# A change to a kernel

A Trainium2 kernel in raw Bass. Each change is traced through the code before it is run; then its result is given, and at the end why.

## The inputs

From the reference program:

~~~python
D_MODEL = 1024
BATCH = 1
SEQ = 512
DEPTH = 1
CHUNK = 64
N_PREV_CHUNKS = 8
BAND_CHUNKS = N_PREV_CHUNKS + 1
N_HEADS = 16
HEAD_DIM = 64
D_ATTN = N_HEADS * HEAD_DIM
D_CONV = D_MODEL
CONV_WIDTH = 3
MAX_REL = 256
D_FF = 4 * D_MODEL
N_BRANCHES = 2
EPS = 1e-6
NEG_INF = -1e30
DEPTH_2 = 2
F32 = jnp.float32
N_MIXERS = 4
GRID_W = 64
MEM_LEN = 256
NORM_EPS = 1e-6
ATT_HEADS = 16
ATT_KV_HEADS = 4
ATT_HEAD_DIM = D_MODEL // ATT_HEADS
ATT_Q_W = ATT_HEADS * ATT_HEAD_DIM
ATT_KV_W = ATT_KV_HEADS * ATT_HEAD_DIM
ROPE_THETA = 10000.0
WINDOW = 128
ATT_BLOCK = 128
NA_ROWS_MAX = 8
NA_COLS = 16
NA_QCOLS = 16
NA_KCOLS = NA_QCOLS + NA_COLS
X_HEADS = 4
X_HEAD_DIM = 128
X_W = X_HEADS * X_HEAD_DIM
HG_KEY_DIM = 128
HG_HEADS = D_MODEL // HG_KEY_DIM
HG_VAL_DIM = D_MODEL // HG_HEADS
HG_W = HG_HEADS * HG_KEY_DIM
HG_CHUNK = 16
SSM_INNER = 2 * D_MODEL
SSM_HEAD_DIM = 64
SSM_HEADS = SSM_INNER // SSM_HEAD_DIM
SSM_GROUPS = 8
SSM_HEADS_PER_GROUP = SSM_HEADS // SSM_GROUPS
def setup_inputs(seed=0):
    out = dict(first_inputs(seed))
    for name, value in second_inputs(seed + 1).items():
        if name != "x":
            out[name + "_2"] = value
    return out
def setup_inputs(seed=0):
    import zlib
    import numpy as np
    out = dict(_drawn_inputs(seed))
    spreads = {}
    factors = {'q_norm_g': 8.0,
     'k_norm_g': 8.0,
     'conv_b': 4.901,
     'b_gate': 8.0,
     'mem_norm_g_2': 4.602,
     'a_sink_2': 8.0,
     'b_lb_logits_2': 60.632,
     'ffn_conv_b_2': 4.283,
     'b_norm_g_2': 8.0}
    for name, (base, spread) in spreads.items():
        noise = np.random.default_rng([zlib.crc32(name.encode()), seed]).standard_normal(out[name].shape)
        drawn = base * np.exp(spread * noise) if base else spread * noise
        out[name] = jnp.asarray(drawn.astype(out[name].dtype))
    for name, factor in factors.items():
        out[name] = (out[name] * factor).astype(out[name].dtype)
    return out
~~~

## The kernel

This version passes the check below. Parts that the changes do not touch are left out, as marked.

~~~python
from contextlib import ExitStack
import numpy as np
import concourse.bass as bass
from concourse import mybir
F32 = mybir.dt.float32
F32R = mybir.dt.float32r
ALU = mybir.AluOpType
ACT = mybir.ActivationFunctionType
P = 128
T = 512
D = 1024
DT = D // P
BLOCKS = T // P
# ... lines 14 to 16 left out
RING = 6
SLOT_TILES = 8
# ... lines 19 to 23 left out
P_BUFS = AHEAD + 2
# ... lines 25 to 32 left out
LEAD = {"qkv", "up0", "memkv", "a_in", "a_out", "ffn_in0", "b_in", "b_out", "ffn_in1"}
STAGES = [
# ... lines 35 to 37 left out
    ("b_in", 44, 8), ("b_out", 8, 12), ("ffn_in1", 2 * FF2, 8), ("ffn_out1", 8, FF2),
# ... lines 39 to 41 left out
for _name, _n in [
    ("norm1_g", 8), ("norm2_g", 8), ("q_g", 1), ("k_g", 1), ("conv_w", 24), ("conv_b", 8), ("b_gate", 16),
    ("norm_g", 64), ("mem_g", 8), ("lb_logits", 32), ("b_norm_g", 8), ("ffn_w", 2 * 3 * FF2), ("ffn_b", 2 * FF2),
    ("sink", 16),
# ... lines 46 to 63 left out
class Stage:
    def __init__(self, name, cbs, kt, first_slot, first_cb, prev):
        self.name, self.cbs, self.kt = name, cbs, kt
        self.first_slot, self.first_cb, self.prev = first_slot, first_cb, prev
        self.slots = cbs * kt // SLOT_TILES
        self.lead = name in LEAD
        self.free = None
    def made(self, c):
        if self.lead and c < BANKS:
            return self.first_slot + BANKS * self.kt // SLOT_TILES
        if self.kt % SLOT_TILES == 0:
            return c * (self.kt // SLOT_TILES) + self.first_slot + self.kt // SLOT_TILES
        return self.first_slot + ((c + 1) * self.kt - 1) // SLOT_TILES + 1
# ... lines 77 to 90 left out
def f32(ap):
    return ap.bitcast(F32)
# ... lines 93 to 98 left out
class Unit:
    def __init__(self, q, k, width, bias, scale, sink, v, out_part, out_cols, last, dst, heads_bias=None):
        self.q, self.k, self.width, self.bias, self.scale, self.sink = q, k, width, bias, scale, sink
        self.v, self.out_part, self.out_cols, self.last, self.dst = v, out_part, out_cols, last, dst
        self.heads_bias = heads_bias
def build(nc, stream, x_in, mem_in, consts_in, rope_in, params_in, masks_in, ext_in, out):
    stages = {}
    slot = cb = 0
    prev = None
    for name, cbs, kt in STAGES:
        prev = stages[name] = Stage(name, cbs, kt, slot, cb, prev)
        slot += prev.slots
        cb += cbs
        assert prev.cbs % BANKS == 0
    n_slots = slot
    assert n_slots % RING == 0
    with ExitStack() as ctx:
        def sem(name):
            return ctx.enter_context(nc.semaphore(name))
        KB = 1024
        base = (nc.sbuf_base + 63) // 64 * 64
        def sb(name, shape, offset, dtype=F32):
            return nc.alloc_sbuf_tensor_at(name, [P] + list(shape), dtype, offset=base + offset)
        w_raw = sb("w_raw", [RING, D], 0)
        w_lo = sb("w_lo", [RING, SLOT_TILES, P], 0, F32R)
        w_hi = sb("w_hi", [RING, SLOT_TILES, P], 24 * KB, F32R)
# ... lines 125 to 149 left out
        def ar(name, shape, kb, dtype=F32):
            return sb(name, shape, arena + int(kb * KB), dtype)
        square = ar("square", [2, T], 70)
        rms = ar("rms", [T], 74)
# ... lines 154 to 165 left out
        probs = ar("probs", [P_BUFS, T], 82)
# ... lines 167 to 182 left out
        probs2 = ar("probs2", [P_BUFS, T], 56)
# ... lines 184 to 220 left out
        loaded = [sem(f"loaded{i}") for i in range(RING)]
        bias_in = [sem(f"bias_in{i}") for i in range(2)]
        zero_made = sem("zero_made")
        hi_made = sem("hi_made")
        split_made = sem("split_made")
        slot_done = sem("slot_done")
# ... lines 227 to 256 left out
        pt_made = sem("pt_made")
# ... lines 258 to 283 left out
        units1, units_win, units_x = [], [], [[], []]
        for h in range(HEADS):
            off = HEAD_DIM * (h % 2)
            for t in range(BLOCKS):
                units1.append(Unit(
                    q=qk[off:off + HEAD_DIM, h // 2, t * P:(t + 1) * P], k=qk[off:off + HEAD_DIM, DT + h // 2, 0:(t + 1) * P],
                    width=(t + 1) * P, bias=toeplitz[:, h % 2, T - (t + 1) * P:T], scale=1.0, sink=None,
# ... lines 291 to 294 left out
            for t in range(BLOCKS):
                lo, hi = max(0, t - 1), min(BLOCKS, t + 2)
                m = CONST_COLS["win_mask"] + (lo - t + 1) * P
                units_win.append(Unit(
                    q=q_win[off:off + HEAD_DIM, h // 2, t * P:(t + 1) * P], k=k_win[off:off + HEAD_DIM, kv // 2, lo * P:hi * P],
                    width=(hi - lo) * P, bias=consts[:, m:m + (hi - lo) * P], scale=1.0, sink=(param("sink", h), small["neg_sink"][:, h:h + 1]),
                    v=[v_win[:, b, kv * HEAD_DIM:(kv + 1) * HEAD_DIM] for b in range(lo, hi)],
                    out_part=off, out_cols=(t * P, (t + 1) * P), last=h % 2 == 1 and t == BLOCKS - 1,
                    dst=o2[:, h // 2, :]))
        for layer in range(2):
            for h in range(X_HEADS):
                for t in range(BLOCKS):
                    units_x[layer].append(Unit(
                        q=xq[:, h, t * P:(t + 1) * P], k=mem_k[layer][:, h, :], width=MEM, bias=small["zero"][:].to_broadcast([P, MEM]),
                        scale=float(P) ** -0.5, sink=None, v=[mem_v[layer][:, b, h * P:(h + 1) * P] for b in range(MEM // P)],
                        out_part=0, out_cols=(t * P, (t + 1) * P), last=t == BLOCKS - 1,
                        dst=o2[:, h + (0 if layer else DT), :]))
        CONV_TILES = stages["conv"].cbs * DT // len(units1)
# ... lines 313 to 315 left out
        MEM_INPUT = xq_turn(stages["a_in"].cbs - 1)
# ... lines 317 to 321 left out
        X_FIRST = len(units_win)
        B_IN_TILES = 3
        HEAD_TILES = [0, 8, 16, 26, 36, 40]
        b_in_turn = lambda j: ((j + 1) * DT - 1) // B_IN_TILES
        def conv_slots(i):
            return stages["conv"].first_slot + CONV_TILES * i // SLOT_TILES
        def win_slots(i):
# ... lines 329 to 332 left out
            return stages["a_in"].first_slot + (xq_tiles + mem_tiles + out_tiles) // SLOT_TILES
        def b_in_slots(i):
            return stages["b_in"].first_slot + (X_HEADS * DT + min(B_IN_TILES * (i + 1), 5 * DT)) // SLOT_TILES
        block = ctx.enter_context(nc.Block())
        @block.sync
        def _(sp):
            sp.dma_start(w_raw[:, 0, :], stream[0]).then_inc(loaded[0], 16)
            sp.dma_start(params[:], params_in).then_inc(params_loaded, 16)
            for i in range(X_PARTS):
                part = slice(i * DT // X_PARTS, (i + 1) * DT // X_PARTS)
                sp.dma_start(x_res[:, part, :], x_in[:, part, :]).then_inc(x_loaded[i], 16)
            sp.dma_start(w_raw[:, 1, :], stream[1]).then_inc(loaded[1], 16)
            sp.dma_start(consts[:], consts_in).then_inc(small_in, 16)
            for s in range(2, RING):
                sp.dma_start(w_raw[:, s, :], stream[s]).then_inc(loaded[s], 16)
            sp.dma_start(masks_f32[:], masks_in).then_inc(masks_loaded, 16)
            with sp.Fori(1, n_slots // RING, 1) as it:
                for s in range(RING):
                    sp.wait_ge(slot_done, it * RING + (s + 1 - RING))
                    sp.dma_start(w_raw[:, s, :], stream[bass.ds(it * RING + s, 1)].rearrange("a p n -> p (a n)"))\
                        .then_inc(loaded[s], 16)
            for i in range(0, DT, 2):
                sp.wait_ge(x_ready, 3 * DT + i + 2)
                sp.dma_start(out[:, i:i + 2, :], x_res[:, i:i + 2, :]).then_inc(stored, 16)
# ... lines 357 to 375 stand in the diff
                n_ = min(upto - nxt, upto if c == cbs else min(2, c - nxt))
                plan[c] = list(range(nxt, nxt + n_))
                nxt += n_
            return plan
        @block.tensor
        def _(pe):
            n = {"sq": 0, "y": 0, "rms": 0, "v": 0, "unit": 0, "o": 0, "h": 0}
            t_free = []
            def take_t(sem_, value):
                if t_free:
                    pe.wait_ge(*t_free[0])
                t_free[:] = [(sem_, value)]
            def three_passes(st, ps, s, t, x_hi, x_lo, k, cols):
                hi, lo = w_hi[:, s, t, :], w_lo[:, s, t, :]
                nc.tensor.matmul(ps, hi, x_hi[:, k, 0:cols], start=(k == 0), stop=False)
                nc.tensor.matmul(ps, hi, x_lo[:, k, 0:cols], start=False, stop=False)
                mm = nc.tensor.matmul(ps, lo, x_hi[:, k, 0:cols], start=False, stop=(k == st.kt - 1))
                if t == SLOT_TILES - 1:
                    mm.then_inc(slot_done, 1)
# ... lines 395 to 400 left out
            def products(st, c, x_hi, x_lo, ready=None):
                bank_free(st, c)
                for k in range(st.kt):
                    tile = c * st.kt + k
                    if tile % SLOT_TILES == 0:
                        pe.wait_ge(split_made, st.first_slot + tile // SLOT_TILES + 1)
                    if ready is not None:
                        ready(k)
                    three_passes(st, acc[st.bank(c)][:], (st.first_slot + tile // SLOT_TILES) % RING,
                                 tile % SLOT_TILES, x_hi, x_lo, k, T)
            def lead_step(st, k, x_hi, x_lo, cols=T):
                for c in range(BANKS):
# ... lines 413 to 415 left out
                    if tile % SLOT_TILES == 0:
                        pe.wait_ge(split_made, st.first_slot + tile // SLOT_TILES + 1)
                    three_passes(st, acc[st.bank(c)][:, 0:cols], (st.first_slot + tile // SLOT_TILES) % RING,
# ... lines 419 to 425 left out
            def block_tiles(st, first, end, x_hi, x_lo, cols=T):
                for tile in range(first, end):
# ... lines 428 to 430 left out
                    if tile % SLOT_TILES == 0:
                        pe.wait_ge(split_made, st.first_slot + tile // SLOT_TILES + 1)
                    three_passes(st, acc[st.bank(c)][:, 0:cols], (st.first_slot + tile // SLOT_TILES) % RING,
# ... lines 434 to 446 left out
            def sum_square(i, tiles, ones, cols=T, sq=square):
                if i == 0:
                    n["rms"] += 1
                    take_t(rms_ready, n["rms"])
# ... lines 451 to 469 left out
            def attention(units, p, p_t, also):
                u0 = n["unit"]
                def scores(i):
                    if i >= len(units):
                        return
                    u = units[i]
                    if u0 + i >= 2:
                        pe.wait_ge(s_used, u0 + i - 1)
                    nc.tensor.matmul(ps_s[(u0 + i) % 2][:, 0:u.width], u.q, u.k, start=True, stop=True).then_inc(s_ready, 1)
                def turn(i):
                    u = units[i]
                    take_t(pt_ready, u0 + i + 1)
                    pe.wait_ge(pn_ready, u0 + i + 1)
                    src = p[:, (u0 + i) % P_BUFS, :]
                    for b in range(u.width // P):
                        mm = nc.tensor.transpose(ps_t[:, b * P:(b + 1) * P], src[:, b * P:(b + 1) * P], const("ident"))
                    mm.then_inc(pt_made, 1)
                def weigh(i):
                    u = units[i]
                    if n["o"]:
                        pe.wait_ge(o_taken, n["o"])
                    pe.wait_ge(pt_ready, u0 + i + 1)
                    rows = u.v[0].shape[1]
                    for b in range(u.width // P):
                        mm = nc.tensor.matmul(ps_o[u.out_part:u.out_part + rows, u.out_cols[0]:u.out_cols[1]], u.v[b],
                                              p_t[:, (u0 + i) % 2, b * P:(b + 1) * P],
                                              start=(b == 0), stop=(b == u.width // P - 1))
                    mm.then_inc(pv_done, 1)
                    if u.last:
                        n["o"] += 1
                for i in range(AHEAD + 1):
                    scores(i)
                for i in range(len(units)):
                    scores(i + AHEAD + 1)
                    turn(i)
                    if i:
                        weigh(i - 1)
                    for work in also.get(i, []):
                        work()
                weigh(len(units) - 1)
                n["unit"] += len(units)
# ... lines 511 to 528 left out
            attention(units1, probs, probs_t, {
                i: [lambda i=i: block_tiles(conv_st, CONV_TILES * i, CONV_TILES * (i + 1), h_hi, h_lo)] for i in range(len(units1))})
# ... lines 531 to 543 left out
            def post_norm():
                n["rms"] += 1
                n["y"] += 1
                take_t(rms_ready, n["rms"])
# ... lines 548 to 588 left out
            also = {i: [] for i in range(len(units_win) + len(units_x[0]))}
            first_xq, end_xq = XQ_FIRST * DT, st.cbs * DT
            for i, a in enumerate(range(first_xq, end_xq, XQ_TILES)):
                also[i].append(lambda a=a: block_tiles(st, a, min(a + XQ_TILES, end_xq), h_hi, h_lo))
            also[MEM_SUMS].append(mem_sums)
            for k in range(DT):
                also[MEM_LEAD[k]].append(lambda k=k: mem_lead(k))
            for c in range(BANKS, mem_st.cbs):
                if c % 8 >= 4:
                    also[mem_turn(c) + 1].append(lambda c=c: transpose_v(mem_st, c, normed[:, c % 2, :], MEM // P))
            for i in range((mem_st.cbs - BANKS) * DT // MEM_TILES):
                first = BANKS * DT + MEM_TILES * i
                also[MEM_FIRST + i].append(lambda first=first: block_tiles(mem_st, first, first + MEM_TILES, h_hi, h_lo, MEM))
# ... lines 602 to 604 left out
            also[X_FIRST - AHEAD - 2].append(mem_ready)
# ... lines 606 to 609 left out
            for k, turn_ in enumerate(A_OUT_TURNS):
                also[X_FIRST + turn_].append(lambda k=k: out_lead(k))
            n["h"] += DT
            attention(units_win + units_x[0], probs2, probs2_t, also)
# ... lines 614 to 621 left out
            def head_in(h, j):
                if h < HG_HEADS:
                    first = (X_HEADS + 5 * h) * DT
                    block_tiles(st, first + HEAD_TILES[j], first + HEAD_TILES[j + 1], h_hi, h_lo)
                else:
                    out_lead(2 * j)
                    out_lead(2 * j + 1)
            def out_lead(k):
                pe.wait_ge(o_ready, DT + 12 + k + 1)
                lead_step(stages["b_out"], k, o_hi3, o_lo2)
# ... lines 632 to 634 left out
            attention(units_x[1], probs2, probs2_t, {
                i: [lambda a=a: block_tiles(st, first + a, first + min(a + B_IN_TILES, 5 * DT), h_hi, h_lo)]
                for i, a in enumerate(range(B_IN_TILES, 5 * DT, B_IN_TILES))})
            def head_scores(h, part):
# ... lines 639 to 656 left out
                if part == 0:
                    if h:
                        pe.wait_ge(hg_chain, h)
                    else:
                        pe.wait_ge(s_used, n["unit"])
# ... lines 662 to 704 left out
            for h in range(HG_HEADS):
                head_in(h + 1, 0)
                if h:
                    head_updates(h - 1, 1)
                head_in(h + 1, 1)
# ... lines 710 to 712 left out
                head_in(h + 1, 2)
                if h:
                    sum_square(0, 1, const("ones"), sq=ffn_tmp[:, 0:1, :])
                else:
                    head_in(1, 3)
                    head_in(1, 4)
                head_scores(h, 0)
                head_keys(h, 0)
                if h:
                    head_in(h + 1, 3)
                head_scores(h, 1)
                head_keys(h, 1)
                if h:
                    head_in(h + 1, 4)
# ... lines 727 to 733 left out
            mixer_out(stages["b_out"], o_hi3)
            conv_mlp(1)
        @block.scalar
        def _(act):
            n = {"sq": 0, "y": 0, "rms": 0, "unit": 0, "slot": 0}
            def split_to(upto):
                for slot in range(n["slot"], min(upto, n_slots)):
                    s = slot % RING
                    act.wait_ge(loaded[s], 16 * (slot // RING + 1))
                    nc.scalar.activation(w_hi[:, s, :, :].rearrange("p t n -> p (t n)"), w_raw[:, s, :], ACT.Copy).then_inc(hi_made, 1)
                    n["slot"] = slot + 1
            def ahead(done):
                split_to(done + RING - 2)
# ... lines 747 to 752 left out
            def post_norm(st, sq=square):
                for i in range(DT):
                    ahead(st.made(i))
# ... lines 756 to 762 left out
                    else:
                        act.wait_ge(slot_done, st.made(i))
# ... lines 765 to 768 left out
            def root(sums, scale, eps, cols=T, dst=rms, summed=sq_used):
                act.wait_ge(summed, sums)
                if n["rms"]:
                    act.wait_ge(rms_used, n["rms"])
                nc.scalar.activation(dst[:, 0:cols], ps_t[:, 0:cols], ACT.Sqrt, scale=scale, bias=eps).then_inc(rms_ready, 1)
                n["rms"] += 1
            def norm(src, sem_, first, cols=T, sq=square, after=None, then=0):
                for i in range(DT):
                    if after is not None:
                        ahead(after.made(i) if i < 2 else then - 3)
                    act.wait_ge(sem_, first + i + 1)
                    squared(src[:, i, 0:cols], cols, sq)
                ahead(then)
                root(n["sq"], 1.0 / D, small["eps_d"][:], cols)
            def attention(units, p, p_t, slots, also):
                u0 = n["unit"]
                def exps(i):
                    if i >= len(units):
                        return
                    u, b = units[i], (u0 + i) % P_BUFS
                    act.wait_ge(s_used, u0 + i + 1)
                    nc.scalar.activation(p[:, b, 0:u.width], p[:, b, 0:u.width], ACT.Exp, scale=-1.0,
                                         bias=small["neg_max"][:, b:b + 1],
                                         accum_out=small["row_sum"][:, b:b + 1]).then_inc(p_ready, 1)
                    if u.sink is not None:
                        nc.scalar.activation(small["sink_exp"][:, b:b + 1], u.sink[0], ACT.Exp,
                                             bias=small["neg_max"][:, b:b + 1]).then_inc(sink_ready, 1)
                    if u.heads_bias is not None and i >= BLOCKS:
                        load_bias(i + BLOCKS)
                def take(i):
                    u, b = units[i], (u0 + i) % 2
                    act.wait_ge(pt_made, u0 + i + 1)
                    if u0 + i >= 2:
                        act.wait_ge(pv_done, u0 + i - 1)
                    nc.scalar.activation(p_t[:, b, 0:u.width], ps_t[:, 0:u.width], ACT.Copy).then_inc(pt_ready, 1)
                def load_bias(i):
                    if i >= len(units) or not units[i].heads_bias[1]:
                        return
                    h = units[i].heads_bias[0]
                    if h >= 2:
                        act.wait_ge(s_used, u0 + i - BLOCKS)
                    act.dma_start(toeplitz[:, h % 2, :], ext_in[h]).then_inc(bias_in[h % 2], 16)
                if units[0].heads_bias is not None:
                    load_bias(0)
                    load_bias(BLOCKS)
                ahead(slots(0))
                for i in range(AHEAD):
                    exps(i)
                for i in range(len(units)):
                    ahead(slots(i))
                    take(i)
                    exps(i + AHEAD)
                    if i in also:
                        also[i]()
                n["unit"] += len(units)
            split_to(1)
            act.wait_ge(setup_done, 1)
            for i in range(DT):
                split_to(i // 2)
# ... lines 828 to 831 left out
            for c in range(2 * DT + 1):
                if c < 2 * DT:
                    ahead(st.made(c))
# ... lines 835 to 840 left out
            attention(units1, probs, probs_t, conv_slots, {})
            for c in range(2 * DT):
                ahead(stages["gate"].made(c))
# ... lines 844 to 846 left out
            norm(x_res, stages["out"].free, 0, after=stages["out"], then=stages["up0"].first_slot + 3)
# ... lines 848 to 850 left out
            def gelus(layer):
                for i in range(FF2):
                    ahead(stages[f"ffn_in{layer}"].made(2 * i))
# ... lines 854 to 856 left out
            norm(x_res, stages["down1"].free, 0, after=stages["down1"], then=stages["a_in"].first_slot + 3)
# ... lines 858 to 861 left out
            also = {MEM_INPUT + 1 + i // 2: lambda i=i: mem_squares([i, i + 1]) for i in range(0, DT, 2)}
            also[MEM_SUMS] = lambda: root(n["sq"], 1.0 / D, small["eps_d"][:], MEM)
            attention(units_win + units_x[0], probs2, probs2_t, win_slots, also)
            post_norm(stages["a_out"])
            norm(x_res, x_ready, 0, then=stages["ffn_in0"].first_slot + 3)
            gelus(0)
            post_norm(stages["ffn_out0"], sq=ffn_tmp)
            norm(x_res, x_ready, DT, then=stages["b_in"].first_slot + 3)
            attention(units_x[1], probs2, probs2_t, b_in_slots, {})
            st = stages["b_in"]
            v0 = DT + 8 + 2
            def head_act(h, j, func, done):
                if 0 <= h < HG_HEADS:
                    ahead(st.made(X_HEADS + 5 * h + j))
                    act.wait_ge(st.free, X_HEADS + 5 * h + j + 1)
                    t_ = hg_in[h % 2][:, j, :]
                    nc.scalar.activation(t_, t_, func).then_inc(done, 1)
            def head_in(h):
                for j in (2, 3):
                    head_act(h, j, ACT.Sigmoid, hg_sig)
                head_act(h, 0, ACT.Silu, hg_silu_q)
                head_act(h - 1, 4, ACT.Silu, hg_silu_g)
# ... lines 884 to 893 left out
            head_in(0)
            for h in range(HG_HEADS):
                at = st.first_slot + X_HEADS + 5 * (h + 1)
# ... lines 897 to 911 left out
                ahead(at + 2)
# ... lines 913 to 916 left out
                ahead(at + 3)
                if h:
                    head_root()
                head_keys(h, 0)
                head_in(h + 1)
                ahead(at + 4)
                head_keys(h, 1)
            ahead(at + 5)
            head_square(HG_HEADS - 1)
            head_root()
            post_norm(stages["b_out"])
            norm(x_res, x_ready, 2 * DT, then=stages["ffn_in1"].first_slot + 3)
            gelus(1)
            post_norm(stages["ffn_out1"], sq=ffn_tmp)
# ... lines 931 to 937 stand in the diff
                    step(nc.vector.tensor_copy(hi, src))
                    step.wait()
                    step(nc.vector.tensor_tensor(lo, src, f32(hi), ALU.subtract), sem_)
                else:
                    step(nc.vector.tensor_scalar(hi, src, gain, None, ALU.mult))
                    step.wait()
                    step(nc.vector.scalar_tensor_tensor(lo, src, gain, f32(hi), ALU.mult, ALU.subtract), sem_)
            def invert_rms(dst, src=rms, cols=T):
                n["rms"] += 1
                dve.wait_ge(rms_ready, n["rms"])
                step.wait()
                step(nc.vector.reciprocal(dst[:, 0:cols], src[:, 0:cols]), rms_used)
            def layer_input(src, gain, cols=T, tiles=range(DT)):
                for i in tiles:
                    split(src[:, i, 0:cols], h_hi[:, i, 0:cols], h_lo[:, i, 0:cols], h_ready, gain(i))
            def add_norm(gain, next_gain=None):
                n["y"] += 1
                invert_rms(rstd, cols=BLOCKS)
                step.wait()
                dims = [P, BLOCKS, P]
                step(nc.vector.tensor_tensor(normed[:, 1, :].rearrange("p (b n) -> p b n", n=P),
                                             const("ident").unsqueeze(1).to_broadcast(dims),
                                             rstd[:, 0:BLOCKS].unsqueeze(2).to_broadcast(dims), ALU.mult), y_diag)
                dve.wait_ge(y_rstd, n["y"])
                for i in range(DT):
                    step.wait()
                    t_ = normed[:, i % 2, :]
                    step(nc.vector.scalar_tensor_tensor(t_, y_all[:, i, :], gain(i), ps_o[:], ALU.mult, ALU.mult),
                         o_taken if i == DT - 1 else None)
                    step.wait()
                    step(nc.vector.tensor_tensor(x_res[:, i, :], x_res[:, i, :], t_, ALU.add), x_ready)
# ... lines 969 to 975 stand in the diff
                for i in range(DT + 1):
                    if i < DT - 1:
                        take(st, i, y_all[:, i, :])
                    if i:
                        dve.wait_ge(y_sq, DT * n["y"] + i)
                        step.wait()
                        if i == 1:
                            step(nc.vector.tensor_copy(rstd_in[:], sq[:, 0, :]), y_sq_used)
                        else:
                            step(nc.vector.tensor_tensor(rstd_in[:], rstd_in[:], sq[:, (i - 1) % 2, :], ALU.add), y_sq_used)
# ... lines 986 to 992 stand in the diff
                    step(nc.vector.tensor_tensor(dst, src, by, ALU.mult), st.free)
                else:
                    step(nc.vector.scalar_tensor_tensor(dst, src, factor, by, ALU.mult, ALU.mult), st.free)
            def feat_v(st, c, buf, cols=T):
                if n["v"] >= 1:
                    dve.wait_ge(vt_done, n["v"])
                scaled(st, c, buf[:, c % 2, 0:cols])
            def tok_v(dst):
                n["v"] += 1
                dve.wait_ge(vt_done, n["v"])
# ... lines 1003 to 1009 stand in the diff
                    dve.wait_ge(s_ready, u0 + i + 1)
                    if u.heads_bias is not None and u.heads_bias[1]:
                        h = u.heads_bias[0]
                        dve.wait_ge(bias_in[h % 2], 16 * (h // 2 + 1))
                        dve.wait_ge(*step(nc.vector.memset(toeplitz[0:CHUNK, h % 2, T - CHUNK:T], NEG)))
                    if u0 + i >= P_BUFS:
                        dve.wait_ge(pt_made, u0 + i - P_BUFS + 1)
                    step(nc.vector.tensor_tensor_reduce(p[:, b, 0:u.width], ps_s[(u0 + i) % 2][:, 0:u.width], u.bias, -u.scale,
                                                        3e38 if u.sink is None else u.sink[1], ALU.add, ALU.min,
                                                        small["neg_max"][:, b:b + 1]), s_used)
                def scale(i):
                    u, b = units[i], (u0 + i) % P_BUFS
                    total = small["row_sum"][:, b:b + 1]
                    dve.wait_ge(p_ready, u0 + i + 1)
                    if u.sink is not None:
                        n["sink"] += 1
                        dve.wait_ge(sink_ready, n["sink"])
                        step(nc.vector.tensor_scalar(total, total, small["sink_exp"][:, b:b + 1], None, ALU.add))
                        step.wait()
                    inverse = step(nc.vector.reciprocal(small["inv_sum"][:, b:b + 1], total))
                    dve.wait_ge(*inverse)
                    step(nc.vector.tensor_scalar(p[:, b, 0:u.width], p[:, b, 0:u.width], small["inv_sum"][:, b:b + 1], None,
                                                 ALU.mult), pn_ready)
                    if i + AHEAD < len(units):
                        top(i + AHEAD)
                def out_of(i):
                    if units[i].last:
# ... lines 1037 to 1046 stand in the diff
                    if i:
                        out_of(i - 1)
                out_of(len(units) - 1)
                n["unit"] += len(units)
            for dst, value in [("eps_d", EPS), ("eps_q", HEAD_DIM * EPS), ("eps_v", EPS)]:
# ... lines 1052 to 1060 stand in the diff
            step.wait()
            step(nc.vector.tensor_scalar(small["k_g8"][:], param("k_g"), float(HEAD_DIM) ** 0.5, None, ALU.mult))
            step.wait()
            c = PARAM_COLS["sink"]
            step(nc.vector.tensor_scalar(small["neg_sink"][:], params[:, c:c + HEADS], -1.0, None, ALU.mult))
            step.wait()
            c = PARAM_COLS["b_gate"]
            step(nc.vector.tensor_scalar(small["half_gate_b"][:], params[:, c:c + 16], 0.5, None, ALU.mult))
            lb = lambda d, l: params[:, PARAM_COLS["lb_logits"] + 16 * d + 8 * l:PARAM_COLS["lb_logits"] + 16 * d + 8 * l + 8]
            ex = lambda d, l: small["lb_exp"][:, 16 * d + 8 * l:16 * d + 8 * l + 8]
            for d in range(2):
                step.wait()
                step(nc.vector.tensor_tensor(small["lower"][:, 8 * d:8 * d + 8], lb(d, 0), lb(d, 1), ALU.max))
                for l in range(2):
                    step.wait()
                    step(nc.vector.tensor_tensor(ex(d, l), lb(d, l), small["lower"][:, 8 * d:8 * d + 8], ALU.subtract),
# ... lines 1077 to 1105 left out
                i, part = divmod(c, 3)
                t_, u = ffn_tmp[:, 0, :], ffn_tmp[:, 1, :]
                scaled(conv_st, c, t_ if part == 0 else u)
                step.wait()
                if part == 1:
                    w = [param("conv_w", 8 * k + i) for k in range(3)]
                    step(nc.vector.tensor_tensor(u, u, t_, ALU.mult))
                    step.wait()
                    step(nc.vector.tensor_scalar(t_, u, w[2], param("conv_b", i), ALU.mult, ALU.add))
                    step.wait()
                    step(nc.vector.scalar_tensor_tensor(t_[:, 1:T], u[:, 0:T - 1], w[1], t_[:, 1:T], ALU.mult, ALU.add))
                    step.wait()
                    step(nc.vector.scalar_tensor_tensor(t_[:, 2:T], u[:, 0:T - 2], w[0], t_[:, 2:T], ALU.mult, ALU.add))
                elif part == 2:
                    step(nc.vector.tensor_tensor(y_conv[:, i, :], u, t_, ALU.mult))
# ... lines 1121 to 1127 stand in the diff
                split(y_conv[:, i, :], y_hi[:, i, :], y_lo[:, i, :], y_ready)
            for i in range(DT):
                split(o_all[:, i, :], o_hi1[:, i, :], o_lo1[:, i, :], o_ready)
            for c in range(2 * DT):
                scaled(stages["gate"], c, gates[:, c, :])
            st = stages["proj"]
            dve.wait_ge(gate_ready, 2 * DT)
# ... lines 1135 to 1141 stand in the diff
                step(nc.vector.tensor_tensor(gates[:, i, :], gates[:, i, :], gates[:, DT + i, :], ALU.add))
# ... lines 1143 to 1149 stand in the diff
            layer_input(x_res, lambda i: param("norm2_g", i))
            invert_rms(rstd_in)
            for half in range(2):
# ... lines 1153 to 1159 stand in the diff
                    step(nc.vector.tensor_tensor(t_, t_, t_, ALU.mult))
# ... lines 1161 to 1167 stand in the diff
                invert_rms(rstd_in)
                st = stages[f"ffn_in{layer}"]
                def conv(i):
                    g, t_ = hid_tmp[:, i, :], ffn_tmp[:, i % 2, :]
                    w = [param("ffn_w", (3 * layer + k) * FF2 + i) for k in range(3)]
                    scaled(st, 2 * i, g)
                    step.wait()
                    step(nc.vector.tensor_scalar(t_, g, w[1], param("ffn_b", layer * FF2 + i), ALU.mult, ALU.add))
                    step.wait()
                    step(nc.vector.scalar_tensor_tensor(t_[:, 1:T], g[:, 0:T - 1], w[0], t_[:, 1:T], ALU.mult, ALU.add))
                    step.wait()
                    step(nc.vector.scalar_tensor_tensor(t_[:, 0:T - 1], g[:, 1:T], w[2], t_[:, 0:T - 1], ALU.mult, ALU.add),
                         conv_ready)
                def hidden(i):
                    up, t_ = hid_tmp[:, i, :], ffn_tmp[:, i % 2, :]
# ... lines 1183 to 1186 left out
                    split(t_, hid_hi[:, i, :], hid_lo[:, i, :], hid_ready)
# ... lines 1188 to 1195 left out
            def split_out(i, o_hi):
                split(o2[:, i, :], o_hi[:, i, 0:T], o_lo2[:, i, :], o_ready)
# ... lines 1198 to 1231 left out
                if j >= 4:
                    tok_v(mem_v[layer][:, :, (j - 4) * P:(j - 3) * P])
            also = {i: [] for i in range(len(units_win) + len(units_x[0]))}
            for c in range(XQ_FIRST, st.cbs):
                also[xq_turn(c)].append(lambda c=c: scaled(st, c, xq[:, c - 12, :]))
            also[MEM_INPUT].append(lambda: dve.wait_ge(mem_loaded, 16))
            for i in range(DT):
                also[MEM_INPUT + i // 2].append(lambda i=i: layer_input(mem, lambda i: param("mem_g", i), MEM, [i]))
            also[MEM_SUMS + 1].append(lambda: invert_rms(rstd_in, cols=MEM))
            for c in range(mem_st.cbs):
                also[MEM_FIRST + c // 2 - 1 if c < BANKS else mem_turn(c)].append(lambda c=c: mem_block(c))
                if c >= BANKS:
                    also[mem_turn(c) + 1].append(lambda c=c: mem_tokens(c))
            for i in range(DT):
# ... lines 1246 to 1252 stand in the diff
            invert_rms(rstd_in)
            st = stages["b_in"]
            for j in range(X_HEADS):
                scaled(st, j, xq[:, j, :])
            def head_in(h, j):
# ... lines 1258 to 1266 stand in the diff
            by_chunk = lambda ap: ap.rearrange("p (c t) -> p c t", t=HG_CHUNK)
            key, qd, grow, qb = (hg_key_f, hg_key_b), (hg_qd_f, hg_qd_b), (hg_grow_f, hg_grow_b), (hg_qb_f, hg_qb_b)
            small_of = lambda name, d: small[name + "_" + "fb"[d]]
            for t_ in [*hg_level_k, end_f, end_b]:
                step.wait()
                step(nc.vector.memset(t_[:], 0.0))
            def near_of(d, side, level):
                return (near_f, near_b)[d][:, (3 * side + level) * CHUNKS:(3 * side + level + 1) * CHUNKS]
            def head_decays(h):
                for d in range(2):
                    f_ = hg_in[h % 2][:, 2 + d, :]
                    i = 8 * d + h
                    dve.wait_ge(hg_sig, 2 * h + d + 1)
                    step.wait()
# ... lines 1281 to 1291 left out
                for d in range(2):
# ... lines 1293 to 1308 left out
                    step(nc.vector.tensor_tensor(by_chunk(b_), end[:, 1:CHUNKS + 1].unsqueeze(2).to_broadcast(
                        [P, CHUNKS, HG_CHUNK]), by_chunk(b_), ALU.subtract), hg_rest)
# ... lines 1311 to 1317 left out
            def head_levels(h):
                def decayed(dst, src, d, side, level, half, done=None):
# ... lines 1320 to 1330 left out
                    step(nc.vector.tensor_tensor(dst, src, by, ALU.mult), done)
# ... lines 1332 to 1348 left out
            def head_scores(h, part):
                dve.wait_ge(hg_st, 3 * h + part + 1)
                into = [hg_s_f, hg_s_b]
                def keep(d, level, bank, at, done=None):
# ... lines 1353 to 1367 left out
                    step(nc.vector.copy_predicated(dst, mask, src), done)
# ... lines 1369 to 1379 left out
            def head_states(h):
                for d, state in enumerate([hg_state_f, hg_state_b]):
# ... lines 1382 to 1384 left out
                    for i in range(BLOCKS - 1):
                        b = BLOCKS - 2 - i if d else i
                        done = hg_chain if d and i == BLOCKS - 2 else None
                        step.wait()
                        if i == 0:
                            step(nc.vector.tensor_copy(state[:, b, :], u_[:, b, :]), done)
                        else:
                            over = b + d
                            step(nc.vector.scalar_tensor_tensor(state[:, b, :], state[:, b + 2 * d - 1, :], blk[:, over:over + 1],
                                                                u_[:, b, :], ALU.mult, ALU.add), done)
# ... lines 1395 to 1402 left out
            for h in range(HG_HEADS):
                head_decays(h)
                if h < HG_HEADS - 1:
                    head_in(h + 1, 0)
                if h:
                    head_states(h - 1)
                if h == HG_HEADS - 1:
                    head_in(h + 1, 0)
                head_queries(h)
                head_in(h + 1, 1)
                head_levels(h)
                head_in(h + 1, 2)
# ... lines 1415 to 1417 left out
                head_in(h + 1, 3)
# ... lines 1419 to 1422 left out
                head_in(h + 1, 4)
# ... lines 1424 to 1463 left out
def layout(a):
# ... lines 1465 to 1473 left out
    a_in, a_out, b_out = a["a_w_in_2"][0], a["a_w_out_2"][0], a["b_w_out_2"][0]
# ... lines 1475 to 1481 left out
    order = [win[:24], conv, blocks["w_gate"], proj, blocks["w_out"],
             up[:HALF], down[:, :HALF], up[HALF:], down[:, HALF:],
             weight_tiles(a_in), weight_tiles(a["w_mem_kv_2"][0]), weight_tiles(a["w_mem_kv_2"][1]), weight_tiles(a_out), ffn_in(0), weight_tiles(a["ffn_w_out_2"][0]),
             b_in, weight_tiles(np.concatenate([b_out[D:], b_out[:D]], 0)), ffn_in(1), weight_tiles(a["ffn_w_out_2"][1])]
# ... lines 1486 to 1514 left out
~~~

## The check

Each version is built for the chip and then run in the instruction-level simulator with its race detector on. The run must end, and the outputs must be finite and agree with the reference within bounds. A version can fail by a data race, a semaphore race, a deadlock, NaN or inf, wrong values, a read of memory that it has not written, or a refusal by the build. The simulator fills memory that was never written with NaN and refuses most reads of bytes that still belong to an earlier tile.

## Change 1, to the kernel above

~~~diff
--- before.py
+++ after.py
@@ -357,19 +357,7 @@
             sp.wait_ge(stored, 16 * DT // 2)
         @block.gpsimd
         def _(pool):
-            def split(it, s):
-                raw = w_raw[:, s, :]
-                hi = w_hi[:, s, :, :].rearrange("p t n -> p (t n)")
-                lo = w_lo[:, s, :, :].rearrange("p t n -> p (t n)")
-                pool.wait_ge(hi_made, it * RING + (s + 1))
-                nc.gpsimd.tensor_tensor(lo, raw, f32(hi), ALU.subtract).then_inc(split_made, 1)
             nc.gpsimd.memset(small["zero"][:], 0.0).then_inc(zero_made, 1)
-            pool.wait_ge(zero_made, 1)
-            for s in range(RING):
-                split(0, s)
-            with pool.Fori(1, n_slots // RING, 1) as it:
-                for s in range(RING):
-                    split(it, s)
         def lagged(cbs, first, upto):
             plan, nxt = {}, 0
             for c in range(first, cbs + 1):
@@ -931,7 +919,19 @@
         @block.vector
         def _(dve):
             step = Order(dve, dve_own)
-            n = {"y": 0, "rms": 0, "v": 0, "unit": 0, "sink": 0}
+            n = {"y": 0, "rms": 0, "v": 0, "unit": 0, "sink": 0, "slot": 0}
+            def split_to(upto):
+                for slot in range(n["slot"], min(upto, n_slots)):
+                    s = slot % RING
+                    dve.wait_ge(hi_made, slot + 1)
+                    lo, hi = [w[:, s, :, :].rearrange("p t n -> p (t n)") for w in (w_lo, w_hi)]
+                    step(nc.vector.tensor_tensor(lo, w_raw[:, s, :], f32(hi), ALU.subtract), split_made)
+                    n["slot"] = slot + 1
+            def ahead(done):
+                split_to(done + RING - 3)
+            def tiles_done(st, c):
+                ahead(st.made(c))
+                dve.wait_ge(slot_done, st.made(c))
             def split(src, hi, lo, sem_, gain=None):
                 step.wait()
                 if gain is None:
@@ -969,7 +969,7 @@
                     if next_gain is not None:
                         split(x_res[:, i, :], h_hi[:, i, :], h_lo[:, i, :], h_ready, next_gain(i))
             def take(st, c, dst):
-                dve.wait_ge(slot_done, st.made(c))
+                tiles_done(st, c)
                 step.wait()
                 step(nc.vector.tensor_copy(dst, acc[st.bank(c)][:]), st.free)
             def take_y(st, sq):
@@ -986,7 +986,7 @@
                 take(st, DT - 1, y_all[:, DT - 1, :])
             def scaled(st, c, dst, factor=None):
                 cols = dst.shape[-1]
-                dve.wait_ge(slot_done, st.made(c))
+                tiles_done(st, c)
                 step.wait()
                 src, by = acc[st.bank(c)][:, 0:cols], rstd_in[:, 0:cols]
                 if factor is None:
@@ -1003,7 +1003,7 @@
                 step.wait()
                 blocks = dst.shape[1]
                 step(nc.vector.tensor_copy(dst, ps_t[:, 0:blocks * P].rearrange("p (b n) -> p b n", n=P)), v_ready)
-            def attention(units, p, also):
+            def attention(units, p, slots, also):
                 u0 = n["unit"]
                 def top(i):
                     u, b = units[i], (u0 + i) % P_BUFS
@@ -1037,10 +1037,12 @@
                         dve.wait_ge(pv_done, u0 + i + 1)
                         step.wait()
                         step(nc.vector.tensor_copy(units[i].dst, ps_o[:]), o_taken)
+                ahead(slots(0))
                 step.wait()
                 for i in range(AHEAD):
                     top(i)
                 for i in range(len(units)):
+                    ahead(slots(i))
                     scale(i)
                     for work in also.get(i, []):
                         work()
@@ -1052,9 +1054,11 @@
                 step.wait()
                 step(nc.vector.memset(small[dst][:], value), setup_done if dst == "eps_v" else None)
             dve.wait_ge(params_loaded, 16)
+            split_to(1)
             for i in range(X_PARTS):
                 dve.wait_ge(x_loaded[i], 16)
                 layer_input(x_res, lambda i: param("norm1_g", i), tiles=range(i * DT // X_PARTS, (i + 1) * DT // X_PARTS))
+            split_to(RING - 2)
             dve.wait_ge(masks_loaded, 16)
             step.wait()
             step(nc.vector.tensor_copy(masks[:], masks_f32[:]))
@@ -1121,7 +1125,7 @@
             also = {i: [] for i in range(len(units1) + 1)}
             for c in range(conv_st.cbs):
                 also[conv_turn(c)].append(lambda c=c: conv(c))
-            attention(units1, probs, also)
+            attention(units1, probs, conv_slots, also)
             for work in also[len(units1)]:
                 work()
             for i in range(DT):
@@ -1135,7 +1139,7 @@
             for i in range(DT):
                 for b in range(2):
                     g = gates[:, DT * b + i, :]
-                    dve.wait_ge(slot_done, st.made(2 * i + b))
+                    tiles_done(st, 2 * i + b)
                     step.wait()
                     step(nc.vector.scalar_tensor_tensor(g, g, 1.0, acc[st.bank(2 * i + b)][:], ALU.add, ALU.mult), st.free)
                 step.wait()
@@ -1143,7 +1147,7 @@
                 split(gates[:, i, :], h_hi[:, i, :], h_lo[:, i, :], m_ready)
             st = stages["out"]
             for i in range(DT):
-                dve.wait_ge(slot_done, st.made(i))
+                tiles_done(st, i)
                 step.wait()
                 step(nc.vector.scalar_tensor_tensor(x_res[:, i, :], acc[st.bank(i)][:], 0.5, x_res[:, i, :], ALU.mult, ALU.add),
                      st.free)
@@ -1153,7 +1157,7 @@
                 st = stages[f"up{half}"]
                 for i in range(HALF):
                     t_ = u_tmp[:, i % 2, :]
-                    dve.wait_ge(slot_done, st.made(i))
+                    tiles_done(st, i)
                     step.wait()
                     step(nc.vector.scalar_tensor_tensor(t_, acc[st.bank(i)][:], 0.0, rstd_in[:], ALU.max, ALU.mult), st.free)
                     step.wait()
@@ -1161,7 +1165,7 @@
                     split(t_, u_hi[:, i, :], u_lo[:, i, :], u_ready)
                 st = stages[f"down{half}"]
                 for i in range(DT):
-                    dve.wait_ge(slot_done, st.made(i))
+                    tiles_done(st, i)
                     step.wait()
                     step(nc.vector.tensor_tensor(x_res[:, i, :], acc[st.bank(i)][:], x_res[:, i, :], ALU.add), st.free)
             def conv_mlp(layer, next_gain):
@@ -1246,7 +1250,7 @@
                 also[X_FIRST + i].append(lambda i=i: split_out(i, o_hi2))
             for j in range(X_HEADS - 1):
                 also[X_FIRST + BLOCKS * (j + 1) + 1].append(lambda j=j: split_out(DT + j, o_hi2))
-            attention(units_win + units_x[0], probs2, also)
+            attention(units_win + units_x[0], probs2, win_slots, also)
             split_out(DT + X_HEADS - 1, o_hi2)
             mixer_out(0)
             conv_mlp(0, lambda i: param("norm_g", 32 + i))
@@ -1258,9 +1262,10 @@
                 if h < HG_HEADS:
                     scaled(st, X_HEADS + 5 * h + j, hg_in[h % 2][:, j, :])
                 else:
+                    ahead(stages["b_out"].first_slot + j)
                     for i in [(4, 5), (), (6, 7), (8, 9), (10,)][j]:
                         split_out(i, o_hi3)
-            attention(units_x[1], probs2, {b_in_turn(j): [lambda j=j: head_in(0, j)] for j in range(5)})
+            attention(units_x[1], probs2, b_in_slots, {b_in_turn(j): [lambda j=j: head_in(0, j)] for j in range(5)})
             for s_ in (hg_s_f, hg_s_b):
                 step.wait()
                 step(nc.vector.memset(s_[:], 0.0))
~~~

### Trace

1. The diff, hunk by hunk.
- Pool: `split`, `pool.wait_ge(zero_made, 1)`, the six static splits and the Fori loop go. The memset of `small["zero"]` with `.then_inc(zero_made, 1)` stays.
- Vector: `n["slot"]`, `split_to`, `ahead` and `tiles_done` are added. They touch `w_raw`, `w_hi`, `w_lo`, `hi_made`, `split_made` and `slot_done`.
- `take`, `scaled`, gates/proj, out, up and down: `dve.wait_ge(slot_done, ...)` becomes `tiles_done`.
- Vector `attention` gains `slots` and calls `ahead(slots(i))`. The three callers pass `conv_slots`, `win_slots` and `b_in_slots`.
- Setup gains `split_to(1)` and `split_to(RING - 2)`.
- `head_in` for h = 8 gains `ahead(stages["b_out"].first_slot + j)`.

2. Is the new vector instruction legal, and does it preserve the data? `w_raw` is [6, 1024] fp32 at offset 0, 24 KiB. `w_lo` is [6, 8, 128] F32R, also at offset 0, so each slot of `w_lo` covers the same 4 KiB as its raw slot. `lo = raw - f32(hi)` is in place with equal element order, as on Pool. `tensor_tensor` has no 2-port mode, so the two-halves hazard of copies does not arise. All tensors start at partition 0, so the two SBUF inputs share a quadrant. The operation is sound.

3. Is the slot ring still ordered? Trip for slot 0: SP loads it, ACT waits `loaded[0] >= 16` and makes hi, DVE waits `hi_made >= 1`, writes lo, and increments `split_made` to 1. PE waits `split_made, ... + 1`. For slot 6, SP waits `slot_done >= 1` (it = 1, s = 0), and that increment is attached to the last matmul over slot 0, which itself follows `split_made >= 1`. ACT then waits `loaded[0] >= 32`, and DVE waits `hi_made >= 7`. For the last slot, `min(upto, n_slots)` bounds the loop. The raw overwrite, the hi rewrite and the lo rewrite all sit behind `slot_done`. The ring is closed by that wait.

4. Can two engines increment `split_made`? Pool's increment is deleted, and the only printed incrementer is DVE through `step(..., split_made)`, in slot order. The body of `Order` is not printed. Printed uses such as `step(..., h_ready)` followed by `step.wait()` show that it accepts a foreign semaphore. No semaphore race is visible.

5. Is a missing `step.wait()` before the new subtraction harmful? It reads DMA and ACT output, both behind `hi_made`, and writes bytes that on DVE only the splits of the same ring slot touch, which the ring of step 3 orders. Nothing on DVE feeds it. Every consumer behind `tiles_done`, for example in `take`, still calls `step.wait()` after it. No same-engine dependency is opened.

6. Does vector pacing stall on ACT? DVE `ahead(done)` reaches slots below done + 3, and ACT `ahead(done)` reaches slots below done + 4. In the gate stage, DVE at c needs `hi_made >= made(c) + 3`, while ACT has already run `ahead(made(c))`, giving made(c) + 4. ACT's highest slot, index done + 3, needs slot_done of done - 2, which is in the past. This pair closes.

7. Does PE outrun DVE in attention? `CONV_TILES` is 3 over 64 units (24 * 8 / 64). At turn i, PE consumes up to tile 3(i+1). At i = 0, DVE splits through first + 3, and PE needs slot first. At i = 30, `conv_slots` is first + 11, DVE has first + 14 slots, and PE needs through tile 92, slot 11. At i = 63, `conv_slots` is first + 23, and PE needs slot 23. All fit. The interior of `win_slots` is left out, so its margin cannot be counted.

8. What about a lead stage? The last `tiles_done` of `out` is i = 7, where `made` is up0's first slot, so DVE has split three up0 slots. It then runs `layer_input` and enters `invert_rms(rstd_in)`, waiting for `rms_ready`. With two `ps_s` buffers, `ps_t` and `ps_o`, `BANKS` is likely four, so the lead would use four slots. The fourth is split only after `invert_rms`. If PE issues the lead steps for k = 6 and 7 before its last square sum, a cycle forms: PE waits on `split_made`, DVE on `rms_ready`, ACT on `sq_used`. The lines fixing that PE order are left out. This stays a possible hang, not a shown one.

9. The end of b_in: for h = 8, `ahead(b_out.first_slot + j)` reaches first + 3 + j slots. PE `head_in(8, j)` runs out_lead(2j) and (2j+1). With four banks and j = 4, that is k up to 9, tiles through 39, slot 4, against seven split. The count fits.

10. Now the removed waits. The removed block held `pool.wait_ge(zero_made, 1)` between the memset and the first split. Who else depended on it? `small["zero"][:].to_broadcast([P, MEM])` is the bias of every `units_x` unit. DVE reads it as `u.bias` in `tensor_tensor_reduce`, after `dve.wait_ge(s_ready, u0 + i + 1)`.

11. Follow the old order: memset completes, `zero_made` = 1, Pool passes the wait, the split increments `split_made`, PE waits on `split_made`, PE increments `s_ready`, and DVE waits on `s_ready` and reads zero. Every link was present.

12. Follow the new order: Pool issues the memset and `zero_made` becomes 1. Pool has no further printed instruction. `split_made` now comes from DVE, whose chain starts at `loaded` and `hi_made`, neither of which touches Pool. Could `setup_done` cover it? That increment is on DVE's own memset of `eps_v`, so it does not. Could DVE's additions wait on `zero_made`? `split_to` waits only on `hi_made`, and `tiles_done` only on `slot_done`. The printed code has no waiter left for `zero_made`. The Block orders nothing between engines while it runs.

13. Does the long time gap save it? The first such read, at unit 64 + 64, comes long after the memset, so the value would be zero and the numbers right. However, the engines are independent and are ordered only through semaphores, as the Trainium skill's architecture overview states. A race detector judges order, not elapsed time. Pool's write and DVE's read of the same bytes are unordered.

14. Weighing: the weight ring, operand rules and attention counts hold. The lead-stage hang depends on an unseen PE order, and would come earlier if real. The lost `zero_made` edge follows from printed lines on every schedule, unless an unseen line waits on it. The forecast is a data race on `small["zero"]` at the first cross-attention unit.

Verdict before the run: it fails with a data race (chance of passing: 13 in 100).

### Result

The version failed with a data race.

~~~text
RaceCondition: Single-core race (core 0)
READ(zero_58) without proper synchronization with prior op WRITE(zero_58) which is Pool instruction #5, but this READ is only synchronized with Pool instructions through #4.
Prior Instruction I-240 :  PL Memset out=[dt.float32@zero_58_set:[[1, 128], [1, 1]]] mode=Const constant=0  update:S[zero_made]++1
Current Instruction I-18434 : DVE TENSOR_TENSOR_REDUCE_ADD_MIN wait:S[pt_made]>=124 out=[dt.float32@probs2_113_set+1536:[[2560, 128], [1, 256]], dt.float32@neg_max_67_set+3:[[5, 128], [1, 1]]] in=[dt.float32@ps_s0_set:[[512, 128], [1, 256]], dt.float32@zero_58_set:[[1, 128], [0, 256]], 300000000000000000000000000000000000000, -0.08838834764831845] isa_opcode=174 verify=True op_name=TENSOR_TENSOR_REDUCE_ADD_MIN rd1_en=True subdim=0 shape=CustomDveShape.TTSS imm2=0.0 row=1 perf_max=0 stateful=False 
~~~

## Trying a fix

Steps 10 to 12 found it: moving the splits, with their `split_made` increments, off Pool cut the path. The write is Memset I-240, Pool #5; the read is DVE I-18434 on `zero_58_set`, with column +3 and `pt_made` >= 124 placing it at unit 128. A `zero_made` wait on DVE must replace that path.

~~~diff
--- before.py
+++ after.py
@@ -1051,4 +1051,5 @@
                 out_of(len(units) - 1)
                 n["unit"] += len(units)
+            dve.wait_ge(zero_made, 1)
             for dst, value in [("eps_d", EPS), ("eps_q", HEAD_DIM * EPS), ("eps_v", EPS)]:
                 step.wait()
~~~

The memset completes before `zero_made` reaches 1, so every later DVE read of `small["zero"]` is ordered after it. ACT work behind `setup_done` is covered too, because that increment follows the wait. The memset waits for nothing, so no cycle opens. The failing read at unit 128 shows that the earlier stages ran. What remains is a hang in later lead stages or the b_in loop, where three slots of DVE lead meet partly unseen orders; their printed counts fit. Chance of passing: 82 in 100.

The patched version passed the check.

The run confirms the order and shows no second fault in the simulator; the patched version was not run on a chip. The wait cures the fault and keeps the whole change. It gives up any DVE setup work before the memset. Placed just before the attention over `units_win + units_x[0]`, it would still order the DVE reads of `small["zero"]` but not cover ACT work behind `setup_done`. The deleted wait alone did not carry the path: kept on Pool without the splits behind it, it would order nothing for DVE, because no later Pool instruction would raise a semaphore. For the later lead stages, "their printed counts fit" leans on left-out lines; the pass bears out only the outcome.

## Why change 1 failed

The deciding rule is that engines are ordered only through semaphores, as the Trainium skill's architecture overview has it; the message reports a read that no such order ties to the memset. Before the change, Pool's own splits carried the memset's completion to DVE by way of PE. A chip guarantees no order either, yet the memset is Pool's first printed work and the read comes 128 units in, so actual harm is likely rare; the failing version was not run there.

The trace in hindsight. Steps 10 to 12 decided it, and step 13 placed the read at the right unit.

Step 9's count holds if lead tiles are numbered k × BANKS + c, in a line that is left out: with four banks, k = 9 ends at 9 × 4 + 3 = 39, slot 4. The printed code points to that order. `made` gives every lead bank the same slot. Numbered c × 12 + k, tile 15 would raise `slot_done` at k = 3, while slot 0 is still in use.

Step 8 guessed both the bank count and the PE order. In the same tile order, its "k = 6 and 7" is right: tile 24, the first of the fourth slot, comes at k = 6. The patched version keeps that pacing and ends, so the simulator shows no hang there. Step 7 left `win_slots` uncounted; that pass covers it too, in the simulator. Its "through first + 3" at i = 0 is one slot too many: `ahead` stops below first + 3, so the last slot split is first + 2, and PE's need of slot first is still met.

To carry over. When work moves off an engine, list the waits and the increments deleted with it and check that each remaining write of that engine still reaches its readers through some semaphore, including readers ordered only indirectly by the moved work.
